# A change to a kernel

A Trainium2 kernel in Tile for eight cores. Each change is traced through the code before it is run; then its result is given, and at the end why.

## The inputs

From the reference program:

~~~python
D_MODEL = 1024
BATCH = 1
SEQ = 256
DEPTH = 2
CHUNK = 64
N_A = DEPTH // 2
N_B = DEPTH - N_A
D_FF = 2816
GMLP_WIDTH = 4 * D_MODEL
GMLP_HALF = GMLP_WIDTH // 2
GMLP_WINDOW = 128
GMLP_GROUPS = 8
GMLP_GROUP_DIM = GMLP_HALF // GMLP_GROUPS
N_HEADS = 16
HEAD_DIM = D_MODEL // N_HEADS
LEFT_CHUNKS = 8
BAND = (LEFT_CHUNKS + 1) * CHUNK
LEFT_PAD = LEFT_CHUNKS * CHUNK
MAX_REL = 4 * CHUNK
N_REL = (CHUNK - 1) + MAX_REL + 1
ALPHA = (2.0 * DEPTH) ** 0.25
BETA = (8.0 * DEPTH) ** -0.25
LN_EPS = 1e-5
N_MOD = 9
kernel_name = "hybrid_gmlp_yoco_chunk_attention_encoder"
_drawn_inputs = setup_float32
def setup_float32(seed: int = 0) -> dict:
    key = jax.random.key(0)
    ks = jax.random.split(key, 24)
    D = D_MODEL
    f32 = jnp.float32
    nrm = lambda k, shape: jax.random.normal(k, shape, dtype=f32)
    v_scale = jnp.concatenate([jnp.ones((D,), f32), jnp.full((D,), BETA, f32)])
    return {
        "x": nrm(ks[0], (BATCH, SEQ, D)),
        "c": nrm(ks[1], (BATCH, D)),
        "w_ada": nrm(ks[2], (DEPTH, D, N_MOD * D)) * (0.1 * D ** -0.5),
        "b_ada": nrm(ks[3], (DEPTH, N_MOD * D)) * 0.01,
        "ln_g": 1.0 + 0.01 * nrm(ks[4], (DEPTH, 3, D)),
        "ln_b": 0.01 * nrm(ks[5], (DEPTH, 3, D)),
        "ffn_gu": nrm(ks[6], (DEPTH, 2, D, 2 * D_FF)) * D ** -0.5,
        "ffn_down": nrm(ks[7], (DEPTH, 2, D_FF, D)) * (BETA * D_FF ** -0.5),
        "gmlp_w_in": nrm(ks[8], (N_A, D, GMLP_WIDTH)) * D ** -0.5,
        "gmlp_b_in": 0.01 * nrm(ks[9], (N_A, GMLP_WIDTH)),
        "gmlp_ln_g": 1.0 + 0.01 * nrm(ks[10], (N_A, GMLP_HALF)),
        "gmlp_ln_b": 0.01 * nrm(ks[11], (N_A, GMLP_HALF)),
        "gmlp_w_s": nrm(ks[12], (N_A, GMLP_GROUPS, GMLP_WINDOW, GMLP_WINDOW)) * (0.5 * GMLP_WINDOW ** -0.5),
        "gmlp_b_s": 1.0 + 0.01 * nrm(ks[13], (N_A, GMLP_GROUPS, GMLP_WINDOW)),
        "gmlp_w_out": nrm(ks[14], (N_A, GMLP_HALF, D)) * (BETA * GMLP_HALF ** -0.5),
        "w_ada_kv": nrm(ks[15], (D, 2 * D)) * (0.1 * D ** -0.5),
        "b_ada_kv": 0.01 * nrm(ks[16], (2 * D,)),
        "w_kv": nrm(ks[17], (D, 2 * D)) * D ** -0.5 * v_scale[None, :],
        "attn_w_q": nrm(ks[18], (N_B, D, D)) * D ** -0.5,
        "attn_rel_bias": 0.5 * nrm(ks[19], (N_B, N_HEADS, N_REL)),
        "attn_w_o": nrm(ks[20], (N_B, D, D)) * (BETA * D ** -0.5),
    }
def setup_float32(seed=0):
    import zlib
    import numpy as np
    out = dict(_drawn_inputs(seed))
    spreads = {}
    factors = {'b_ada': 8.0,
     'gmlp_b_in': 8.0,
     'gmlp_ln_g': 64.0,
     'gmlp_ln_b': 64.0,
     'gmlp_b_s': 54.774,
     'w_ada_kv': 5.077,
     'b_ada_kv': 27.216,
     'attn_rel_bias': 4.599}
    for name, (base, spread) in spreads.items():
        noise = np.random.default_rng([zlib.crc32(name.encode()), seed]).standard_normal(out[name].shape)
        drawn = base * np.exp(spread * noise) if base else spread * noise
        out[name] = __import__('jax').numpy.asarray(drawn.astype(out[name].dtype))
    for name, factor in factors.items():
        out[name] = (out[name] * factor).astype(out[name].dtype)
    return out
def setup_inputs():
    return {k: jnp.asarray(v).astype(jnp.bfloat16) for k, v in setup_float32(0).items()}
~~~

## The kernel

This version passes the check below. Parts that the changes do not touch are left out, as marked.

~~~python
import concourse.bass as bass
from concourse import mybir
F32 = mybir.dt.float32
BF16 = mybir.dt.bfloat16
ALU = mybir.AluOpType
ACT = mybir.ActivationFunctionType
AX = mybir.AxisListType
C8 = ("core_a", "core_b", "hbm")
ALPHA = (2.0 * 2) ** 0.25
EPS = 1e-5
FC = (128, 128, 96)
FF = 352
OUTSTANDING = 3
WARM = (0, 0, 0)
def input_shard_spec():
    return {
        "ffn_down": (None, None, C8, None),
        "gmlp_ln_g": (None, C8),
        "gmlp_ln_b": (None, C8),
        "gmlp_w_s": (None, C8, None, None),
        "gmlp_b_s": (None, C8, None),
        "gmlp_w_out": (None, C8, None),
        "attn_w_q": (None, None, C8),
        "attn_rel_bias": (None, C8, None),
        "attn_w_o": (None, C8, None),
    }
def kernel(tc, ins, outs):
    nc = tc.nc
    out = outs[0]
    G = [list(range(8))]
    with tc.sbuf_pool(name="sb", bufs=1) as sb, tc.sbuf_pool(name="wk", bufs=2) as wk, tc.psum_pool(
        name="pa", bufs=4
    ) as pa, tc.psum_pool(name="pb", bufs=3) as pb, tc.psum_pool(name="pw", bufs=1) as pw:
        cnt = [0]
        def T(shape, dt, name="t"):
            cnt[0] += 1
            return sb.tile(shape, dt, name=f"{name}_{cnt[0]}")
        def R(shape, dt, slot):
            return sb.tile(shape, dt, name="slot_" + slot)
        def K(shape, dt, name):
            return wk.tile(shape, dt, name="k_" + name)
        def P():
            return pa.tile([128, 512], F32, name="mm")
        def PS():
            return pb.tile([128, 512], F32, name="st")
        queue = []
        def dma(out, in_):
            i = nc.sync.dma_start(out=out, in_=in_)
            if len(queue) >= OUTSTANDING:
                tc.add_manual_dep(
                    i.ins,
                    queue[-OUTSTANDING].ins.name,
                    mybir.DependencyInfo(mybir.DependencyClass.Sync, mybir.DependencyReason.DATA),
                    reason="pace",
                )
            queue.append(i)
            if later:
                o, a = later.pop(0)
                nc.sync.dma_start(out=o, in_=a)
            return i
        later = []
        def small(out, in_):
            later.append((out, in_))
        def rows(dst, r, ap, n):
            small(dst[r : r + n, :], ap.rearrange("(q p) -> q p", p=128))
# ... lines 66 to 89 left out
        def load_gu(l, i):
            wg = R([128, 8, 2, FF], BF16, "ada2" if l + i == 2 else f"gu{l}{i}")
            src = ins["ffn_gu"][l, i].rearrange("(k p) n -> p k n", p=128)
            for k in range(0, 8, 4):
                for t in range(2):
                    dma(wg[:, k : k + 4, t, :], src[:, k : k + 4, bass.ds(pid * FF + t * 2816, FF)])
            return wg
        def load_dn(l, i):
            wd = R([128, 3, 1024], BF16, "ada1" if l + i == 2 else f"dn{l}{i}")
            dsrc = ins["ffn_down"][l, i]
            for c in range(3):
                dma(wd[0 : FC[c], c, :], dsrc[c * 128 : c * 128 + FC[c]])
            return wd
        WG, WD = {}, {}
        WG[0, 0] = load_gu(0, 0)
        ada1 = R([128, 8, 7, 128], BF16, "ada1")
        v = ada1[:].rearrange("p k q n -> p k (q n)")
        for k in range(0, 8, 4):
            dma(v[:, k : k + 4, 0:384], w_ada[0][:, k : k + 4, bass.ds(pid * 384 + 2048, 384)])
        WD[0, 0] = load_dn(0, 0)
        w_in = T([128, 8, 2, 256], BF16, "win")
        src = ins["gmlp_w_in"][0].rearrange("(k p) n -> p k n", p=128)
        for k in range(0, 8, 4):
            for t in range(2):
                dma(w_in[:, k : k + 4, t, :], src[:, k : k + 4, bass.ds(pid * 256 + t * 2048, 256)])
        binv = T([128, 256], BF16, "binv")
        small(binv[:], ins["gmlp_b_in"][0][bass.ds(pid * 256 + 2048, 256)].unsqueeze(0).broadcast_to([128, 256]))
        ws = T([128, 128], BF16, "ws")
        small(ws[:], ins["gmlp_w_s"][0, 0])
# ... lines 119 to 126 left out
        w_out = T([128, 2, 1024], BF16, "wout")
# ... lines 128 to 130 left out
        WD[0, 1] = load_dn(0, 1)
# ... lines 132 to 136 left out
        WD[1, 0] = load_dn(1, 0)
# ... lines 138 to 155 left out
        w_o = R([128, 1, 1024], BF16, "ada0")
# ... lines 157 to 164 left out
        ident = T([128, 128], BF16, "ident")
# ... lines 166 to 183 left out
        nc.vector.memset(eps2[:, 1:2], 0.0)
        def table(func):
            nc.scalar.activation(dummy[:], nhalf[:], func)
        plan = {}
        def X(name, shape, dt):
            plan[name] = T(shape, dt, "rx")
# ... lines 190 to 194 left out
        for h in range(2):
            X(("zk", h), [128, 8, 128], BF16)
            X(("vst", h), [128, 8, 2], F32)
            for n in range(6):
                if n < 2:
                    X(("y", n, h), [128, 8, 131], BF16)
                    X(("z", n, h), [128, 8, 128], BF16)
                else:
                    plan["y", n, h] = plan["y", n - 2, h]
                    plan["z", n, h] = plan["z", n - 2, h]
                X(("q", n, h), [128, 8, 2], F32)
        names = list(plan)
        ET = mybir.EngineType
        order = tc.manual_schedule(engines={ET.PE, ET.Activation, ET.DVE})
        with tc.collective(replica_groups=G, shared_outs=[plan[n][:] for n in names], sems=len(names)) as cc, order:
            sem = dict(zip(names, cc.sems))
            def bcast(name, src):
                dst = plan[name]
                cc.remote_dma_broadcast_einops(dst[:], src, remote_sem=sem[name], repeat="R p f -> S p R f")
                cc.wait_inc(sem[name], 16, acquire=[dst[:]])
                return dst
            def a2a(name, src):
                dst = plan[name]
                cc.remote_dma_broadcast_einops(dst[:], src, remote_sem=sem[name], rearrange="R P S F -> S P R F")
                cc.wait_inc(sem[name], 16, acquire=[dst[:]])
                return dst
            pr = pb.tile([128, 128], BF16, name="st")
            nc.tensor.transpose(pr[:, 0:10], ra[0:10, :], ident[0:10, 0:10])
            ca = T([128, 8], BF16, "ca")
            nc.scalar.activation(ca[:], pr[:, 0:8], ACT.Silu)
            b0 = T([128, 2], F32, "b0")
            nc.vector.tensor_copy(b0[:], pr[:, 8:10])
            sx = T([128, 2], F32, "sx")
            junk = T([128, 1024], BF16, "junk")
            for h in range(2):
                nc.scalar.activation(junk[:], xt[:, h, :], ACT.Copy, scale=ALPHA / 8, accum_out=sx[:, h : h + 1])
            scratch = pw.tile([128, 512], F32, name="scratch")
            wsrc = T([128, 512], BF16, "wsrc")
            nc.vector.memset(wsrc[:], 0.0)
            def warm(n):
                for _ in range(n):
                    nc.tensor.matmul(scratch[:], lhsT=ident[:], rhs=wsrc[:], start=True, stop=True)
            def modmm(ps, o0, w, nq, q0=0):
                for q in range(nq):
                    for k in range(8):
                        nc.tensor.matmul(ps[:, o0 + q : o0 + q + 1], lhsT=w[:, k, (q0 + q) * 128 : (q0 + q + 1) * 128], rhs=ca[:, k : k + 1],
                                         start=k == 0, stop=k == 7)
            psx = []
            def transpose_x(h):
                ps = [pa.tile([128, 4, 128], BF16, name="mm") for _ in range(2)]
                for k in range(8):
                    nc.tensor.transpose(ps[k // 4][:, k % 4, :], xt[:, h, k * 128 : (k + 1) * 128], ident[:])
                psx.append(ps)
            xo = T([128, 2, 128], BF16, "xo")
            transpose_x(0)
            transpose_x(1)
            ps = PS()
            modmm(ps, 0, ada0, 2)
            m0 = T([128, 2], F32, "m0")
            nc.vector.tensor_tensor(m0[:], ps[:, 0:2], b0[:], ALU.add)
# ... lines 255 to 263 left out
            def modulate(h):
                for k in range(4):
                    nc.vector.tensor_scalar(h0[h][:, k, :], psx[h][0][:, k, :], M0[:, 8 + k : 9 + k], M0[:, k : k + 1], ALU.mult, ALU.add)
                    c = 4 + k
                    nc.scalar.activation(h0[h][:, c, :], psx[h][1][:, k, :], ACT.Identity, scale=M0[:, 8 + c : 9 + c], bias=M0[:, c : c + 1])
            def own_x():
                nc.vector.tensor_copy(xo[:], xt[:, :, bass.ds(pidv * 128, 128)])
                for h in range(2):
                    p = PS()
                    nc.tensor.matmul(p[:, 0:128], lhsT=xo[:, h, :], rhs=ident[:], start=True, stop=True)
                    nc.vector.tensor_scalar(ax[h][:], p[:, 0:128], ALPHA, None, ALU.mult)
            MOD = T([128, 18, 8], F32, "MOD")
# ... lines 276 to 278 left out
            SB = T([128, 6], F32, "SB")
            lg = cv[:, 0:48].rearrange("p (n c) -> p n c", c=8)
            lb = cv[:, 48:96].rearrange("p (n c) -> p n c", c=8)
            A, B, GB = {}, {}, {}
            def vectors():
                pc = pb.tile([128, 128], BF16, name="st")
# ... lines 285 to 297 left out
            def mods(group):
                w, q0, nq, c0, m0_ = {"A": (ada1, 0, 3, 96, 0), "B": (ada1, 3, 4, 99, 3), "C": (ada2, 0, 3, 105, 9),
                                      "D": (ada2, 3, 6, 108, 12)}[group]
                ps = PS()
                modmm(ps, 0, w[:].rearrange("p k q n -> p k (q n)"), nq, q0)
                ntot = nq
                if group == "B":
                    modmm(ps, 4, vkv, 2)
                    ntot = 6
                ms = T([128, ntot], F32, "ms")
                nc.vector.tensor_tensor(ms[:], ps[:, 0:ntot], cv[:, c0 : c0 + ntot], ALU.add)
                r = bcast("mod" + group, ms[:])
                def rest():
                    nc.vector.tensor_copy(MOD[:, m0_ : m0_ + nq, :].rearrange("p m c -> p (m c)").rearrange("p (r q) -> p r q", r=8), r[:, :, 0:nq])
                    if group == "B":
                        nc.vector.tensor_copy(MOD[:, 7:9, :].rearrange("p m c -> p (m c)").rearrange("p (r q) -> p r q", r=8), r[:, :, 4:6])
                    cl = {"A": [(0, 0, 1)], "B": [(1, 1, 4), ("kv", 2, 7)], "C": [(2, 2, 9)], "D": [(3, 3, 12), (4, 4, 15)]}[group]
                    for key, n, j in cl:
                        a = T([128, 1], F32, "A")
                        b = T([128, 8], F32, "B")
                        b16 = T([128, 8], BF16, "B16")
                        nc.vector.scalar_tensor_tensor(a[:], MOD[:, j + 1, bass.ds(pidv, 1)], 1.0, lg[:, n, bass.ds(pidv, 1)], ALU.add, ALU.mult)
                        nc.vector.scalar_tensor_tensor(b[:], MOD[:, j + 1, :], 1.0, lb[:, n, :], ALU.add, ALU.mult)
                        nc.vector.tensor_tensor(b16[:], b[:], MOD[:, j, :], ALU.add)
                        A[key], B[key] = a, b16
                return rest
            done = set()
            def scaled_ax(n, h):
                if (n, h) in done:
                    return
                done.add((n, h))
                nc.scalar.activation(axA[h][:], ax[h][:], ACT.Copy, scale=A[n][:])
                if n == 2:
                    nc.scalar.activation(axK[h][:], ax[h][:], ACT.Copy, scale=A["kv"][:])
            def gates(n, nk, w, rows_):
                j = {0: 0, 1: 3, 2: 6, 3: 11, 4: 14, 5: 17}[n]
                f = 1.0 if n in (1, 4) else 0.5
                g16 = K([128, 8], BF16, "g16")
                nc.vector.tensor_scalar(g16[:], MOD[:, j, :], f, f, ALU.mult, ALU.add)
                gb = K([128, 1024], BF16, "gb")
                for q in range(2):
                    pg = PS()
                    for d in range(4):
                        k = q * 4 + d
                        nc.tensor.matmul(pg[:, d * 128 : (d + 1) * 128], lhsT=g16[:, k : k + 1].broadcast_to([128, 128]), rhs=ident[:],
                                         start=True, stop=True)
                    nc.scalar.activation(gb[:, q * 512 : (q + 1) * 512], pg[:], ACT.Copy)
                if n > 0:
                    for c in range(nk):
                        m = rows_[c]
                        nc.vector.tensor_tensor(w[0:m, c, 512:1024], w[0:m, c, 512:1024], gb[0:m, 512:1024], ALU.mult)
                GB[n] = gb
            BIAS = {}
            def prep_ffn(key, l, i):
                wg = WG[l, i]
                ps = PS()
                for t in range(2):
                    for c in range(3):
                        w = FC[c]
                        for k in range(8):
                            nc.tensor.matmul(ps[0:w, t * 3 + c : t * 3 + c + 1], lhsT=wg[:, k, t, c * 128 : c * 128 + w],
                                             rhs=B[key][:, k : k + 1], start=k == 0, stop=k == 7)
                bi = T([128, 6], F32, "bi")
                nc.vector.tensor_copy(bi[:].rearrange("p (t c) -> p t c", t=2)[:, :, 0:2], ps[:, 0:6].rearrange("p (t c) -> p t c", t=2)[:, :, 0:2])
                nc.vector.tensor_copy(bi[0:96].rearrange("p (t c) -> p t c", t=2)[:, :, 2:3], ps[0:96, 0:6].rearrange("p (t c) -> p t c", t=2)[:, :, 2:3])
                BIAS[l, i] = bi
            def rstd(n, qr):
                v = K([128, 2], F32, "v1")
                nc.vector.reduce_sum(v[:], qr[:].rearrange("p r s -> p s r"), axis=AX.X)
                r = K([128, 1], F32, "r1")
                nc.gpsimd.tensor_tensor(r[:], v[:, 0:1], nhalf[:], ALU.pow)
                return r, v
            def start_st(n, r, v):
                st = K([128, 3], F32, "st3")
                nc.scalar.activation(st[:, 2:3], v[:, 1:2], ACT.Identity, scale=r[:], bias=SB[:, n : n + 1])
                return st
            def rstd_bc(r):
                pr = PS()
                nc.tensor.matmul(pr[:, 0:128], lhsT=r[:].broadcast_to([128, 128]), rhs=identf[:], start=True, stop=True)
                rbt = K([128, 128], F32, "rbt")
                nc.vector.tensor_copy(rbt[:], pr[:, 0:128])
                return rbt
            def residual(n, h, z, rbt):
                xn = K([128, 128], F32, "xn")
                nc.vector.scalar_tensor_tensor(xn[:], z[:], own[:, n : n + 1], rbt[:], ALU.mult, ALU.mult)
                nc.scalar.activation(ax[h][:], xn[:], ACT.Identity, bias=own[:, 6 + n : 7 + n])
                if n + 1 in A and (n + 1 != 2 or "kv" in A):
                    scaled_ax(n + 1, h)
            def finish(n, h, st, nk, lhs, rhs):
                warm(WARM[1])
                pd = [P(), P()]
                for c in range(nk):
                    for q in range(2):
                        nc.tensor.matmul(pd[q][:], lhsT=lhs(c), rhs=rhs(c, q), start=c == 0, stop=c == nk - 1)
                yield
                ys = K([128, 8, 131], BF16, "ys")
                gb = GB[n]
                pv = [p[:].rearrange("p (a b) -> p a b", a=4) for p in pd]
                gv = gb[:].rearrange("p (a b) -> p a b", a=8)
                nc.vector.scalar_tensor_tensor(ys[:, 0:4, 0:128], pv[0], 1.0, gv[:, 0:4], ALU.mult, ALU.mult, accum_out=st[:, 0:1])
                if n == 0:
                    nc.vector.scalar_tensor_tensor(ys[:, 4:8, 0:128], pv[1], 1.0, gv[:, 4:8], ALU.mult, ALU.mult, accum_out=st[:, 1:2])
                else:
                    nc.scalar.activation(ys[:, 4:8, 0:128], pv[1], ACT.Copy, accum_out=st[:, 1:2])
                nc.vector.tensor_copy(ys[:, :, 128:131], st[:].unsqueeze(1).broadcast_to([128, 8, 3]))
                yr = a2a(("y", n, h), ys[:])
                yield
                warm(WARM[0])
                py = PS()
                nm = K([128, 1], BF16, "nm")
                with nc.allow_low_precision("mean"):
                    nc.vector.reduce_sum(nm[:], yr[:, :, 128:131], axis=AX.XY)
                for r in range(8):
                    nc.tensor.matmul(py[:, 0:128], lhsT=yr[:, r, 0:128], rhs=ident[:], start=r == 0, stop=False)
                nc.tensor.matmul(py[:, 0:128], lhsT=nm[:].broadcast_to([128, 128]), rhs=identm[:], start=False, stop=True)
                yield
                scaled_ax(n, h)
                zs = K([128, 128], BF16, "zs")
                nc.vector.scalar_tensor_tensor(zs[:], py[:, 0:128], A[n][:], axA[h][:], ALU.mult, ALU.add)
                zr = bcast(("z", n, h), zs[:])
                yield
                z = K([128, 128], BF16, "z")
                nc.vector.tensor_tensor(z[:], py[:, 0:128], ax[h][:], ALU.add)
                z2 = K([128, 128], BF16, "z2")
                nc.vector.tensor_tensor(z2[:], z[:], z[:], ALU.mult)
                pq = PS()
                nc.tensor.matmul(pq[:, 1:2], lhsT=z[:], rhs=ga16[:, n : n + 1], start=True, stop=True)
                nc.tensor.matmul(pq[:, 0:1], lhsT=z2[:], rhs=mean16[:], start=True, stop=True)
                sq = K([128, 2], F32, "sq")
                nc.vector.tensor_tensor(sq[:], pq[:, 0:2], eps2[:], ALU.add)
                qr = bcast(("q", n, h), sq[:])
                if n == 2:
                    zk = K([128, 128], BF16, "zk")
                    nc.vector.scalar_tensor_tensor(zk[:], py[:, 0:128], A["kv"][:], axK[h][:], ALU.mult, ALU.add)
                    at["zk", h] = bcast(("zk", h), zk[:])
                yield
                return z, zr, qr
            def ffn(n, l, i, h, z, zr, qr):
                wg, wd = WG[l, i], WD[l, i]
                act = K([128, 3, 128], BF16, "act")
                if n > 0:
                    r, v = rstd(n - 1, qr)
                def mm(c):
                    w = FC[c]
                    pg = P()
                    for t in range(2):
                        for k in range(8):
                            nc.tensor.matmul(pg[0:w, t * 128 : (t + 1) * 128], lhsT=wg[:, k, t, c * 128 : c * 128 + w], rhs=zr[:, k, :],
                                             start=k == 0, stop=k == 7)
                    return pg
                sg, t2 = {}, {}
                def epi1(c, pg):
                    w = FC[c]
                    sg[c] = K([128, 128], F32, "sg")
                    if n == 0:
                        t2[c] = pg[:, 128:256]
                        nc.scalar.activation(sg[c][0:w, :], pg[0:w, 0:128], ACT.Silu)
                    else:
                        t = K([128, 2, 128], F32, "t2")
                        nc.vector.tensor_tensor(t[0:w], pg[0:w, 0:256].rearrange("p (a b) -> p a b", a=2),
                                                rbt[0:w].unsqueeze(1).broadcast_to([w, 2, 128]), ALU.mult)
                        nc.scalar.activation(sg[c][0:w, :], t[0:w, 0, :], ACT.Silu, bias=BIAS[l, i][0:w, c : c + 1])
                        t2[c] = t[:, 1, :]
                def epi2(c):
                    w = FC[c]
                    if n == 0:
                        nc.vector.tensor_tensor(act[0:w, c, :], t2[c][0:w], sg[c][0:w, :], ALU.mult)
                    else:
                        nc.vector.scalar_tensor_tensor(act[0:w, c, :], t2[c][0:w], BIAS[l, i][0:w, 3 + c : 4 + c], sg[c][0:w, :], ALU.add, ALU.mult)
                warm(WARM[2])
                pg = [mm(0), mm(1)]
                if n > 0:
                    rbt = rstd_bc(r)
                epi1(0, pg[0])
                epi1(1, pg[1])
                yield
                pg.append(mm(2))
                yield
                epi2(0)
                epi2(1)
                yield
                epi1(2, pg[2])
                if n > 0:
                    st = start_st(n - 1, r, v)
                else:
                    st = K([128, 3], F32, "st3")
                    nc.scalar.activation(st[:, 2:3], sx[:, h : h + 1], ACT.Copy)
                yield
                epi2(2)
                if n > 0:
                    if n == 3:
                        at["r", h], at["rbt", h] = r, rbt
                    residual(n - 1, h, z, rbt)
                yield
                return (yield from finish(n, h, st, 3, lambda c: act[0 : FC[c], c, :], lambda c, q: wd[0 : FC[c], c, q * 512 : (q + 1) * 512]))
            gm = {}
            def prep_gmlp():
                pt = pb.tile([128, 128], BF16, name="st")
                nc.tensor.transpose(pt[:], ws[:], ident[:])
                wsT = T([128, 128], BF16, "wsT")
                nc.vector.tensor_copy(wsT[:], pt[:])
                nc.vector.memset(wsT[64:128, 0:64], 0.0)
                gm["wsT"] = wsT
                ps = PS()
                nc.tensor.matmul(ps[:, 0:128], lhsT=on16[:], rhs=wsT[:], start=True, stop=True)
                E = T([128, 2, 128], F32, "E")
                for t in range(2):
                    nc.vector.scalar_tensor_tensor(E[:, t, :], ps[:, 0:128], cv[:, 118 + t : 119 + t], bsb[:], ALU.mult, ALU.add)
                gm["E"] = E
            def prep_gmlp2():
                Bb = B[0]
                ps = PS()
                for t in range(2):
                    for k in range(8):
                        nc.tensor.matmul(ps[:, t : t + 1], lhsT=w_in[:, k, 0, t * 128 : (t + 1) * 128], rhs=Bb[:, k : k + 1],
                                         start=k == 0, stop=k == 7)
                bu = T([128, 2], F32, "bu")
                nc.vector.tensor_tensor(bu[:], ps[:, 0:2], cv[:, 114:116], ALU.add)
                pv = PS()
                for k in range(8):
                    nc.tensor.matmul(pv[:, 0:256], lhsT=Bb[:, k : k + 1].broadcast_to([128, 128]), rhs=w_in[:, k, 1, :], start=k == 0, stop=k == 7)
                bv = T([128, 256], F32, "bv")
                nc.vector.tensor_tensor(bv[:], pv[:, 0:256], binv[:], ALU.add)
                gm["bu"], gm["bv"] = bu, bv
            def gmlp(h, z, zr, qr):
# ... lines 523 to 536 left out
                for t in range(2):
                    for k in range(8):
                        nc.tensor.matmul(pu[:, t * 128 : (t + 1) * 128], lhsT=w_in[:, k, 0, t * 128 : (t + 1) * 128], rhs=zr[:, k, :],
                                         start=k == 0, stop=k == 7)
                yield
                nc.vector.tensor_tensor(u[:], pu[:, 0:256].rearrange("p (a b) -> p a b", a=2), rbt[:].unsqueeze(1).broadcast_to([128, 2, 128]), ALU.mult)
                for t in range(2):
                    nc.scalar.activation(u[:, t, :], u[:, t, :], ACT.Gelu, bias=gm["bu"][:, t : t + 1])
                yield
                yield
                residual(0, h, z, rbt)
                st = start_st(0, rr, v1)
                yield
                s2 = K([128, 2], F32, "s2")
                nc.vector.reduce_sum(s2[:], sa[:].rearrange("p r s -> p s r"), axis=AX.X)
                var = K([128, 1], F32, "var")
                nc.vector.scalar_tensor_tensor(var[:], s2[:, 0:1], -1.0 / 2048, s2[:, 0:1], ALU.mult, ALU.mult)
                nc.vector.tensor_scalar(var[:], var[:], s2[:, 1:2], 0.0, ALU.add, ALU.max)
                nc.vector.tensor_scalar(var[:], var[:], 1.0 / 2048, EPS, ALU.mult, ALU.add)
                r = K([128, 1], F32, "vr")
                nc.gpsimd.tensor_tensor(r[:], var[:], nhalf[:], ALU.pow)
                mv = K([128, 1], F32, "mv")
                nc.vector.tensor_scalar(mv[:], s2[:, 0:1], 1.0 / 2048, None, ALU.mult)
                vn = K([128, 256], BF16, "vn")
                nc.vector.tensor_scalar(vn[:], v[:], mv[:], r[:], ALU.subtract, ALU.mult)
                us = K([128, 2, 128], BF16, "us")
                pss = P()
                for t in range(2):
                    nc.tensor.matmul(pss[:, t * 128 : (t + 1) * 128], lhsT=vn[:, t * 128 : (t + 1) * 128], rhs=gm["wsT"][:], start=True, stop=True)
                s1 = K([128, 2, 128], F32, "s1")
                for t in range(2):
                    nc.vector.scalar_tensor_tensor(s1[:, t, :], pss[:, t * 128 : (t + 1) * 128], cv[:, 116 + t : 117 + t], gm["E"][:, t, :], ALU.mult, ALU.add)
                nc.vector.tensor_tensor(us[:], s1[:], u[:], ALU.mult)
                yield
                return (yield from finish(1, h, st, 2, lambda c: us[:, c, :], lambda c, q: w_out[:, c, q * 512 : (q + 1) * 512]))
            kT = [T([128, 128], BF16, "kT") for _ in range(2)]
            vt = [T([128, 128], BF16, "vt") for _ in range(2)]
            at = {}
            def prep_kv():
                Bb = B["kv"]
                ps = PS()
                for k in range(8):
                    nc.tensor.matmul(ps[:, 0:1], lhsT=w_kv[:, k, 0, :], rhs=Bb[:, k : k + 1], start=k == 0, stop=k == 7)
                bk = T([128, 1], F32, "bk")
                nc.vector.tensor_copy(bk[:], ps[:, 0:1])
                pv = PS()
                for k in range(8):
                    nc.tensor.matmul(pv[:, 0:128], lhsT=Bb[:, k : k + 1].broadcast_to([128, 128]), rhs=w_kv[:, k, 1, :], start=k == 0, stop=k == 7)
                bv = T([128, 128], F32, "bvv")
                nc.vector.tensor_copy(bv[:], pv[:, 0:128])
                at["bk"], at["bv"] = bk, bv
            def kv(h):
                zr, rr, rbt = at["zk", h], at["r", h], at["rbt", h]
                pk = P()
                for k in range(8):
                    nc.tensor.matmul(pk[:, 0:128], lhsT=w_kv[:, k, 0, :], rhs=zr[:, k, :], start=k == 0, stop=k == 7)
                for k in range(8):
                    nc.tensor.matmul(pk[:, 128:256], lhsT=zr[:, k, :], rhs=w_kv[:, k, 1, :], start=k == 0, stop=k == 7)
                kk = K([128, 128], F32, "kk")
                nc.vector.tensor_tensor(kk[:], pk[:, 0:128], rbt[:], ALU.mult)
                nc.scalar.activation(kT[h][:], kk[:], ACT.Identity, bias=at["bk"][:])
                nc.vector.scalar_tensor_tensor(vt[h][:], pk[:, 128:256], rr[:], at["bv"][:], ALU.mult, ALU.add)
            def prep_q():
                Bb = B[3]
                ps = PS()
                for k in range(8):
                    nc.tensor.matmul(ps[:, 0:1], lhsT=w_q[:, k, :], rhs=Bb[:, k : k + 1], start=k == 0, stop=k == 7)
                bq = T([128, 1], F32, "bq")
                nc.vector.tensor_scalar(bq[:], ps[:, 0:1], 0.125, None, ALU.mult)
                at["bq"] = bq
            def attn(h, z, zr, qr):
# ... lines 608 to 640 left out
                for e in range(2):
                    t = K([128, 2, 128], BF16, "pT")
                    pp = pa.tile([128, nb, 128], BF16, name="mm")
# ... lines 644 to 646 left out
                    nc.vector.reciprocal(sm[e][:], sm[e][:])
                    pT.append(t)
                yield
                po = PS()
                for e in range(2):
                    es = slice(e * 64, e * 64 + 64)
# ... lines 653 to 655 left out
                for e in range(2):
                    es = slice(e * 64, e * 64 + 64)
                    nc.vector.tensor_scalar(o[:, es], po[:, es], sm[e][:], None, ALU.mult)
                yield
                pt = pb.tile([128, 128], BF16, name="st")
                nc.tensor.transpose(pt[:], o[:], ident[:])
                oT = K([128, 128], BF16, "oT")
                nc.vector.tensor_copy(oT[:], pt[:])
                residual(3, h, z, rbt)
                yield
                return (yield from finish(4, h, st, 1, lambda c: oT[:], lambda c, q: w_o[:, 0, q * 512 : (q + 1) * 512]))
            def final(h, z, zr, qr):
                r, v = rstd(5, qr)
                pf = pa.tile([128, 8, 128], BF16, name="mm")
                for k in range(8):
                    nc.tensor.transpose(pf[:, k, :], zr[:, k, :], ident[:])
                o = K([128, 1024], BF16, "out")
                pv = pf[:].rearrange("p a b -> p (a b)")
                nc.vector.scalar_tensor_tensor(o[:, 0:512], pv[:, 0:512], r[:], bb[:, 0:512], ALU.mult, ALU.add)
                nc.sync.dma_start(out=out[0, h * 128 : (h + 1) * 128, 0:512], in_=o[:, 0:512])
                o2 = K([128, 512], F32, "o2")
                nc.scalar.activation(o2[:], pv[:, 512:1024], ACT.Copy, scale=r[:])
                nc.vector.tensor_tensor(o[:, 512:1024], o2[:], bb[:, 512:1024], ALU.add)
                nc.sync.dma_start(out=out[0, h * 128 : (h + 1) * 128, 512:1024], in_=o[:, 512:1024])
                yield
            def stream(h):
                s = yield from ffn(0, 0, 0, h, None, h0[h], None)
                s = yield from gmlp(h, *s)
                s = yield from ffn(2, 0, 1, h, *s)
                s = yield from ffn(3, 1, 0, h, *s)
                s = yield from attn(h, *s)
                s = yield from ffn(5, 1, 1, h, *s)
                yield from final(h, *s)
            S = [stream(0), stream(1)]
            rest = {}
            def a():
                next(S[0])
            def b():
                next(S[1])
            def m(g):
                rest[g] = mods(g)
            def gate_ffn(n, l, i):
                gates(n, 3, WD[l, i], FC)
            def window(x, y, mid=(), end=()):
                y()
                y()
                for f in mid:
                    f()
                x()
                x()
                y()
                x()
                y()
                x()
                y()
                x()
                for f in end:
                    f()
            modulate(0)
# ... lines 715 to 724 left out
            a()
            rest["A"]()
            gate_ffn(0, 0, 0)
            a()
            b()
            b()
            b()
            b()
            a()
            a()
            a()
            b()
            b()
            prep_gmlp()
            prep_gmlp2()
            table(ACT.Gelu)
            a()
            a()
            b()
            a()
            b()
            m("B")
            a()
            b()
            a()
            rest["B"]()
            gates(1, 2, w_out, (128, 128))
            window(b, a, mid=[lambda: prep_ffn(1, 0, 1), lambda: gate_ffn(2, 0, 1)], end=[lambda: table(ACT.Silu)])
            window(a, b, end=[lambda: m("C")])
            window(b, a, mid=[lambda: rest["C"](), lambda: prep_ffn(2, 1, 0), lambda: gate_ffn(3, 1, 0)])
            window(a, b, mid=[prep_kv], end=[lambda: m("D"), lambda: kv(0)])
            WG[1, 1] = load_gu(1, 1)
            WD[1, 1] = load_dn(1, 1)
            window(b, a, mid=[lambda: rest["D"](), prep_q, lambda: gates(4, 1, w_o, (128,))], end=[lambda: kv(1), lambda: table(ACT.Exp)])
            window(a, b)
            window(b, a, mid=[lambda: prep_ffn(4, 1, 1), lambda: gate_ffn(5, 1, 1)], end=[lambda: table(ACT.Silu)])
            window(a, b)
            window(b, a)
            a()
            b()
            b()
            b()
# ... lines 767 to 770 left out
~~~

## The check

Each version is built for the chip and then run in the instruction-level simulator with its race detector on. The run must end, and the outputs must be finite and agree with the reference within bounds. A version can fail by a data race, a semaphore race, a deadlock, NaN or inf, wrong values, a read of memory that it has not written, or a refusal by the build. The simulator fills memory that was never written with NaN and refuses most reads of bytes that still belong to an earlier tile. Tile gives a tile its slot at its first write; tiles of one tag take their slots in the order in which the code first writes them, while other ready work may be reordered; a deadlock over slots is found when the kernel is built.

## Change 1, to the kernel above

~~~diff
--- before.py
+++ after.py
@@ -8,7 +8,7 @@
 C8 = ("core_a", "core_b", "hbm")
 ALPHA = (2.0 * 2) ** 0.25
 EPS = 1e-5
-FC = (128, 128, 96)
+CS = (0, 128, 224)
 FF = 352
 OUTSTANDING = 3
 WARM = (0, 0, 0)
@@ -97,8 +97,10 @@
         def load_dn(l, i):
             wd = R([128, 3, 1024], BF16, "ada1" if l + i == 2 else f"dn{l}{i}")
             dsrc = ins["ffn_down"][l, i]
-            for c in range(3):
-                dma(wd[0 : FC[c], c, :], dsrc[c * 128 : c * 128 + FC[c]])
+            nc.gpsimd.memset(wd[0:32, 2, :], 0.0)
+            for c in range(2):
+                dma(wd[:, c, :], dsrc[c * 128 : c * 128 + 128])
+            dma(wd[32:128, 2, :], dsrc[256:352])
             return wd
         WG, WD = {}, {}
         WG[0, 0] = load_gu(0, 0)
@@ -205,7 +207,7 @@
                 X(("q", n, h), [128, 8, 2], F32)
         names = list(plan)
         ET = mybir.EngineType
-        order = tc.manual_schedule(engines={ET.PE, ET.Activation, ET.DVE})
+        order = tc.manual_schedule(engines={ET.PE, ET.Activation, ET.DVE, ET.Pool})
         with tc.collective(replica_groups=G, shared_outs=[plan[n][:] for n in names], sems=len(names)) as cc, order:
             sem = dict(zip(names, cc.sems))
             def bcast(name, src):
@@ -329,38 +331,46 @@
                 nc.scalar.activation(axA[h][:], ax[h][:], ACT.Copy, scale=A[n][:])
                 if n == 2:
                     nc.scalar.activation(axK[h][:], ax[h][:], ACT.Copy, scale=A["kv"][:])
-            def gates(n, nk, w, rows_):
+            def gates(n, nk, w):
                 j = {0: 0, 1: 3, 2: 6, 3: 11, 4: 14, 5: 17}[n]
                 f = 1.0 if n in (1, 4) else 0.5
                 g16 = K([128, 8], BF16, "g16")
                 nc.vector.tensor_scalar(g16[:], MOD[:, j, :], f, f, ALU.mult, ALU.add)
                 gb = K([128, 1024], BF16, "gb")
-                for q in range(2):
+                GB[n] = gb
+                def part(q):
                     pg = PS()
                     for d in range(4):
                         k = q * 4 + d
                         nc.tensor.matmul(pg[:, d * 128 : (d + 1) * 128], lhsT=g16[:, k : k + 1].broadcast_to([128, 128]), rhs=ident[:],
                                          start=True, stop=True)
-                    nc.scalar.activation(gb[:, q * 512 : (q + 1) * 512], pg[:], ACT.Copy)
-                if n > 0:
-                    for c in range(nk):
-                        m = rows_[c]
-                        nc.vector.tensor_tensor(w[0:m, c, 512:1024], w[0:m, c, 512:1024], gb[0:m, 512:1024], ALU.mult)
-                GB[n] = gb
+                    return lambda: nc.scalar.activation(gb[:, q * 512 : (q + 1) * 512], pg[:], ACT.Copy)
+                if n == 0:
+                    part(0)()
+                    part(1)()
+                    return
+                late.append(part(1))
+                late.append(part(0))
+                def fold(c):
+                    nc.vector.tensor_tensor(w[:, c, 512:1024], w[:, c, 512:1024], gb[:, 512:1024], ALU.mult)
+                for c in range(nk):
+                    late.append(lambda c=c: fold(c))
             BIAS = {}
             def prep_ffn(key, l, i):
                 wg = WG[l, i]
                 ps = PS()
                 for t in range(2):
                     for c in range(3):
-                        w = FC[c]
                         for k in range(8):
-                            nc.tensor.matmul(ps[0:w, t * 3 + c : t * 3 + c + 1], lhsT=wg[:, k, t, c * 128 : c * 128 + w],
+                            nc.tensor.matmul(ps[:, t * 3 + c : t * 3 + c + 1], lhsT=wg[:, k, t, CS[c] : CS[c] + 128],
                                              rhs=B[key][:, k : k + 1], start=k == 0, stop=k == 7)
                 bi = T([128, 6], F32, "bi")
-                nc.vector.tensor_copy(bi[:].rearrange("p (t c) -> p t c", t=2)[:, :, 0:2], ps[:, 0:6].rearrange("p (t c) -> p t c", t=2)[:, :, 0:2])
-                nc.vector.tensor_copy(bi[0:96].rearrange("p (t c) -> p t c", t=2)[:, :, 2:3], ps[0:96, 0:6].rearrange("p (t c) -> p t c", t=2)[:, :, 2:3])
                 BIAS[l, i] = bi
+                late.append(lambda: nc.vector.tensor_copy(bi[:], ps[:, 0:6]))
+            late = []
+            def flush():
+                while late:
+                    late.pop(0)()
             def rstd(n, qr):
                 v = K([128, 2], F32, "v1")
                 nc.vector.reduce_sum(v[:], qr[:].rearrange("p r s -> p s r"), axis=AX.X)
@@ -383,7 +393,7 @@
                 nc.scalar.activation(ax[h][:], xn[:], ACT.Identity, bias=own[:, 6 + n : 7 + n])
                 if n + 1 in A and (n + 1 != 2 or "kv" in A):
                     scaled_ax(n + 1, h)
-            def finish(n, h, st, nk, lhs, rhs):
+            def finish(n, h, st, nk, lhs, rhs, post):
                 warm(WARM[1])
                 pd = [P(), P()]
                 for c in range(nk):
@@ -401,6 +411,7 @@
                     nc.scalar.activation(ys[:, 4:8, 0:128], pv[1], ACT.Copy, accum_out=st[:, 1:2])
                 nc.vector.tensor_copy(ys[:, :, 128:131], st[:].unsqueeze(1).broadcast_to([128, 8, 3]))
                 yr = a2a(("y", n, h), ys[:])
+                post()
                 yield
                 warm(WARM[0])
                 py = PS()
@@ -438,32 +449,29 @@
                 if n > 0:
                     r, v = rstd(n - 1, qr)
                 def mm(c):
-                    w = FC[c]
                     pg = P()
                     for t in range(2):
                         for k in range(8):
-                            nc.tensor.matmul(pg[0:w, t * 128 : (t + 1) * 128], lhsT=wg[:, k, t, c * 128 : c * 128 + w], rhs=zr[:, k, :],
+                            nc.tensor.matmul(pg[:, t * 128 : (t + 1) * 128], lhsT=wg[:, k, t, CS[c] : CS[c] + 128], rhs=zr[:, k, :],
                                              start=k == 0, stop=k == 7)
                     return pg
                 sg, t2 = {}, {}
                 def epi1(c, pg):
-                    w = FC[c]
                     sg[c] = K([128, 128], F32, "sg")
                     if n == 0:
                         t2[c] = pg[:, 128:256]
-                        nc.scalar.activation(sg[c][0:w, :], pg[0:w, 0:128], ACT.Silu)
+                        nc.scalar.activation(sg[c][:], pg[:, 0:128], ACT.Silu)
                     else:
                         t = K([128, 2, 128], F32, "t2")
-                        nc.vector.tensor_tensor(t[0:w], pg[0:w, 0:256].rearrange("p (a b) -> p a b", a=2),
-                                                rbt[0:w].unsqueeze(1).broadcast_to([w, 2, 128]), ALU.mult)
-                        nc.scalar.activation(sg[c][0:w, :], t[0:w, 0, :], ACT.Silu, bias=BIAS[l, i][0:w, c : c + 1])
+                        nc.vector.tensor_tensor(t[:], pg[:, 0:256].rearrange("p (a b) -> p a b", a=2),
+                                                rbt[:].unsqueeze(1).broadcast_to([128, 2, 128]), ALU.mult)
+                        nc.scalar.activation(sg[c][:], t[:, 0, :], ACT.Silu, bias=BIAS[l, i][:, c : c + 1])
                         t2[c] = t[:, 1, :]
                 def epi2(c):
-                    w = FC[c]
                     if n == 0:
-                        nc.vector.tensor_tensor(act[0:w, c, :], t2[c][0:w], sg[c][0:w, :], ALU.mult)
+                        nc.vector.tensor_tensor(act[:, c, :], t2[c], sg[c][:], ALU.mult)
                     else:
-                        nc.vector.scalar_tensor_tensor(act[0:w, c, :], t2[c][0:w], BIAS[l, i][0:w, 3 + c : 4 + c], sg[c][0:w, :], ALU.add, ALU.mult)
+                        nc.vector.scalar_tensor_tensor(act[:, c, :], t2[c], BIAS[l, i][:, 3 + c : 4 + c], sg[c][:], ALU.add, ALU.mult)
                 warm(WARM[2])
                 pg = [mm(0), mm(1)]
                 if n > 0:
@@ -487,9 +495,9 @@
                 if n > 0:
                     if n == 3:
                         at["r", h], at["rbt", h] = r, rbt
-                    residual(n - 1, h, z, rbt)
-                yield
-                return (yield from finish(n, h, st, 3, lambda c: act[0 : FC[c], c, :], lambda c, q: wd[0 : FC[c], c, q * 512 : (q + 1) * 512]))
+                yield
+                return (yield from finish(n, h, st, 3, lambda c: act[:, c, :], lambda c, q: wd[:, c, q * 512 : (q + 1) * 512],
+                                          lambda: residual(n - 1, h, z, rbt) if n > 0 else None))
             gm = {}
             def prep_gmlp():
                 pt = pb.tile([128, 128], BF16, name="st")
@@ -544,7 +552,6 @@
                     nc.scalar.activation(u[:, t, :], u[:, t, :], ACT.Gelu, bias=gm["bu"][:, t : t + 1])
                 yield
                 yield
-                residual(0, h, z, rbt)
                 st = start_st(0, rr, v1)
                 yield
                 s2 = K([128, 2], F32, "s2")
@@ -568,7 +575,8 @@
                     nc.vector.scalar_tensor_tensor(s1[:, t, :], pss[:, t * 128 : (t + 1) * 128], cv[:, 116 + t : 117 + t], gm["E"][:, t, :], ALU.mult, ALU.add)
                 nc.vector.tensor_tensor(us[:], s1[:], u[:], ALU.mult)
                 yield
-                return (yield from finish(1, h, st, 2, lambda c: us[:, c, :], lambda c, q: w_out[:, c, q * 512 : (q + 1) * 512]))
+                return (yield from finish(1, h, st, 2, lambda c: us[:, c, :], lambda c, q: w_out[:, c, q * 512 : (q + 1) * 512],
+                                          lambda: residual(0, h, z, rbt)))
             kT = [T([128, 128], BF16, "kT") for _ in range(2)]
             vt = [T([128, 128], BF16, "vt") for _ in range(2)]
             at = {}
@@ -661,9 +669,9 @@
                 nc.tensor.transpose(pt[:], o[:], ident[:])
                 oT = K([128, 128], BF16, "oT")
                 nc.vector.tensor_copy(oT[:], pt[:])
-                residual(3, h, z, rbt)
-                yield
-                return (yield from finish(4, h, st, 1, lambda c: oT[:], lambda c, q: w_o[:, 0, q * 512 : (q + 1) * 512]))
+                yield
+                return (yield from finish(4, h, st, 1, lambda c: oT[:], lambda c, q: w_o[:, 0, q * 512 : (q + 1) * 512],
+                                          lambda: residual(3, h, z, rbt)))
             def final(h, z, zr, qr):
                 r, v = rstd(5, qr)
                 pf = pa.tile([128, 8, 128], BF16, name="mm")
@@ -695,17 +703,20 @@
             def m(g):
                 rest[g] = mods(g)
             def gate_ffn(n, l, i):
-                gates(n, 3, WD[l, i], FC)
-            def window(x, y, mid=(), end=()):
+                gates(n, 3, WD[l, i])
+            def window(x, y, mid=(), gap=(), end=()):
                 y()
                 y()
+                flush()
                 for f in mid:
                     f()
                 x()
                 x()
                 y()
+                y()
                 x()
-                y()
+                for f in gap:
+                    f()
                 x()
                 y()
                 x()
@@ -733,31 +744,20 @@
             a()
             a()
             a()
-            b()
-            b()
             prep_gmlp()
             prep_gmlp2()
             table(ACT.Gelu)
-            a()
-            a()
-            b()
-            a()
-            b()
-            m("B")
-            a()
-            b()
-            a()
-            rest["B"]()
-            gates(1, 2, w_out, (128, 128))
-            window(b, a, mid=[lambda: prep_ffn(1, 0, 1), lambda: gate_ffn(2, 0, 1)], end=[lambda: table(ACT.Silu)])
-            window(a, b, end=[lambda: m("C")])
-            window(b, a, mid=[lambda: rest["C"](), lambda: prep_ffn(2, 1, 0), lambda: gate_ffn(3, 1, 0)])
-            window(a, b, mid=[prep_kv], end=[lambda: m("D"), lambda: kv(0)])
+            window(a, b, gap=[lambda: m("B")], end=[lambda: rest["B"](), lambda: gates(1, 2, w_out)])
+            flush()
+            window(b, a, gap=[lambda: prep_ffn(1, 0, 1), lambda: gate_ffn(2, 0, 1)], end=[lambda: table(ACT.Silu)])
+            window(a, b, gap=[lambda: m("C")])
+            window(b, a, mid=[lambda: rest["C"]()], gap=[lambda: prep_ffn(2, 1, 0), lambda: gate_ffn(3, 1, 0)])
+            window(a, b, gap=[prep_kv], end=[lambda: m("D"), lambda: kv(0)])
             WG[1, 1] = load_gu(1, 1)
             WD[1, 1] = load_dn(1, 1)
-            window(b, a, mid=[lambda: rest["D"](), prep_q, lambda: gates(4, 1, w_o, (128,))], end=[lambda: kv(1), lambda: table(ACT.Exp)])
-            window(a, b)
-            window(b, a, mid=[lambda: prep_ffn(4, 1, 1), lambda: gate_ffn(5, 1, 1)], end=[lambda: table(ACT.Silu)])
+            window(b, a, mid=[lambda: rest["D"]()], gap=[prep_q, lambda: gates(4, 1, w_o)], end=[lambda: kv(1), lambda: table(ACT.Exp)])
+            window(a, b, gap=[lambda: prep_ffn(4, 1, 1)])
+            window(b, a, gap=[lambda: gate_ffn(5, 1, 1)], end=[lambda: table(ACT.Silu)])
             window(a, b)
             window(b, a)
             a()
~~~

### Trace

1. Hunks in order.
 - `CS = (0, 128, 224)` replaces `FC`; chunk 2 becomes FF columns 224..351.
 - `load_dn`: a gpsimd memset of `wd[0:32, 2, :]`; rows 256..351 go to partitions 32..127.
 - `ET.Pool` joins the manual order.
 - `gates`: matmuls at once into two `PS()` tiles; for n > 0 the ACT copies and folds are queued in `late`.
 - `prep_ffn`: `ps` stays open until a queued copy of six columns; `flush` empties `late`.
 - `finish` takes `post`, run after the `y` a2a; `residual` moves there.
 - ffn operands become 128 partitions wide.
 - `window`: `flush` after two `y()`, new x/y order, a `gap` list.
 - Main sequence: the hand-unrolled part becomes `window(a, b, ...)`; preparations move to `gap`.

2. Chunk 2 arithmetic. `CS[2] + 128` = 352 = FF, in bounds. Partition p of chunk 2 is FF column 224+p, so p = 0..31 repeats columns 224..255 of chunk 1. In the down product these meet `wd[0:32, 2, :]`, which is zero; p = 32 is column 256, the first row of `dsrc[256:352]`. Each FF column counts once. The fold multiplies zero by a finite gate. Values hold.

3. Who writes the new partitions? `ps`, `pg`, `sg`, `t`, `act` and `bi` are now written on all 128 partitions by the same widened instructions. `wd` is written by memset on 0..31 and DMA on 32..127, disjoint. The memset is into SBUF, which GpSimd can write. For `WD[1, 1]` the slot "ada1" was last read by mods "A" and "B", both earlier in the code. Pool in program order therefore meets no later wait there.

4. `post` order. In `finish`, stage 7 runs `post()`; stage 9's `zs` reads `axA[h]` and stage 10's `z` reads `ax[h]`. `residual` writes `ax[h]`, and `scaled_ax` when the next A exists. Otherwise stage 9's own `scaled_ax(n, h)` writes it. For n = 0, `post` does nothing, which matches the old condition `n > 0`. Bytes are written before they are read.

5. Stage counts. `ffn` has five yields before `finish`, and `finish` has five: 6 = `pd` matmuls, 7 = `ys`, 8 = `py`, 9 = `zs`, 10 = `z` and `pq`. The printed part of `gmlp` also shows five yields before `finish`. The old unrolled sequence b b, a a b a b, m, a b a equals the old `window(a, b)` order, with b in its second half and a entering gmlp. `kv(0)` after the fourth later window needs `at["r", 0]`, set in stage 5 of ffn 3, and that agrees. So x runs stages 1..5 and y runs 6..10. The new order is y6 y7 flush mid x1 x2 y8 y9 x3 gap x4 y10 x5 end.

6. First window, `window(a, b, gap=[m("B")], end=[rest, gates(1)])`. `mods` takes one `PS()` and drains it through `ms` at once. `gates(1, 2, w_out)` holds two `PS()` tiles, and the explicit `flush()` follows directly. Three slots (`name="pb", bufs=3`) suffice here.

7. Second window, `window(b, a, gap=[prep_ffn(1, 0, 1), gate_ffn(2, 0, 1)])`: how many "st" slots are open? Stage y8 wrote `py`, still to be read by y10's `z`. In the gap `prep_ffn` writes `ps`, whose only reader is the lambda in `late`. `gates` then calls `part(1)` and `part(0)`: the argument of `late.append(part(1))` is evaluated at once, so both `pg` tiles are written now and their only readers are again in `late`. That makes four tiles for three slots.

8. Is `part(0)` already stuck? It waits for `py` to be released, by `z = py + ax[h]` on DVE in y10. DVE reaches that after `g16` and x4's work. Here x is gmlp, whose x4 is `start_st` on ACT; its inputs come from x1..x3, whose PE work precedes the gap. Thus PE waits, DVE reads `py`, and the slot comes free. No cycle here; a stall only.

9. y10 next. It does `pq = PS()` and writes it with `nc.tensor.matmul(pq[:, 1:2], ...)`. The three slots now belong to `ps`, `pg` of `part(1)` and `pg` of `part(0)`. None can be released before its `late` lambda runs. Where is the next `flush`? After x5, `table(ACT.Silu)`, and then y6 and y7 of `window(a, b, gap=[m("C")])`. No other call to `flush` lies between.

10. Can a queued reader overtake? PE, ACT and DVE are under `manual_schedule`, so their instructions keep the code's order.
 - The `bi` copy is on DVE behind y10's `sq`, which reads `pq`.
 - The two gate copies are on ACT behind y7's `ys[:, 4:8, 0:128]` copy for n = 1, which reads `pv[1]`. That comes from y6's matmuls, behind `pq` on PE.
 So `pq` waits for a slot, a slot waits for a gate copy or the `bi` copy, and each of those waits for work behind `pq`. The cycle closes on every schedule.

11. Could another tag or bank serve? `py` and `pq` both come from `PS()`, tag "st" in `pb`. `pa` has 4 banks and `pw` 1, so 4+3+1 = 8 banks fill PSUM and nothing spare exists. The `py` slot went to `part(0)`, whose first write comes earlier in the code than `pq`'s.

12. Remaining places. The fourth window (`rest["C"]` in mid; `prep_ffn(2, 1, 0)` and `gate_ffn(3, 1, 0)` in the gap) repeats the same count of three held tiles. `prep_q` with `gates(4)` holds only two, as `prep_q` drains itself, so `pq` would fit. `prep_ffn(4)` alone holds one; `gate_ffn(5)` alone holds two. `attn`'s left-out lines do not bear on the second window. The left-out start of `gmlp` (523 to 536) fits the count of step 5 with no further yield.

13. Weighing. Overlapped chunks, zeroed rows, moved residuals and the Pool order all close. The slot cycle in the second window is certain, since three pending `late` tiles fill the three "st" slots before `pq`. Slot cycles are found while the kernel is built, before any value is computed. The forecast is a deadlock.

Verdict before the run: it deadlocks (chance of passing: 5 in 100).

### Result

The version deadlocked.

~~~text
concourse.bass_interp.DeadlockException: Deadlock detected!
Tile slot_ada2_1598 (needed by I-1599, InstDMACopy from kernel.py::48) is waiting for a slot of tag 'slot_ada2' (without tag= or offset=, a tile's tag is its name) of pool 'sb' (bufs=1); all of that tag's slots are held by slot_ada2_178.
Tile st_989 (needed by I-990, InstMatmult from kernel.py::435) is waiting for a slot of tag 'st' (without tag= or offset=, a tile's tag is its name) of pool 'pb' (bufs=3); all of that tag's slots are held by st_920, st_973, st_978.
If the tiles on a line above must be live at the same time, raise bufs= for their tag or give some of them another tag.
Core 0, ins I-991, InstMatmult from kernel.py::436 deadlocked waiting for instruction I-990, InstMatmult from kernel.py::435 to start in instruction I-991
Core 0, ins I-993, InstTensorTensor from kernel.py::438 deadlocked waiting for instruction I-991, InstMatmult from kernel.py::436 to complete in instruction I-993
Core 0, ins I-993, InstTensorTensor from kernel.py::438 deadlocked waiting for instruction I-990, InstMatmult from kernel.py::435 to complete in instruction I-993
Core 0, ins I-994, InstRemoteDMABroadcastHostgenTriggerAnt from kernel.py::215 deadlocked waiting for instruction I-993, InstTensorTensor from kernel.py::438 to complete in instruction I-994
Core 0, ins I-995, InstRemoteWaitInc from kernel.py::216 deadlocked waiting for instruction I-994, InstRemoteDMABroadcastHostgenTriggerAnt from kernel.py::215 to complete in instruction I-995
Core 0, ins I-997, InstTensorReduce from kernel.py::558 deadlocked waiting for instruction I-993, InstTensorTensor from kernel.py::438 to start in instruction I-997
Core 0, ins I-999, InstTensorScalarPtr from kernel.py::560 deadlocked waiting for instruction I-997, InstTensorReduce from kernel.py::558 to complete in instruction I-999
[cut]
~~~

## Trying a fix

Steps 7, 9 and 10 found it: `st_989` is `pq` (I-990), and `st_920`, `st_973`, `st_978` are `ps`, `part(1)`, `part(0)`. The `slot_ada2` line follows from the stalled PE. The queued readers must come before x4, whose `po` in `attn` meets the same shortage beside `gate_ffn(5)`.

~~~diff
--- before.py
+++ after.py
@@ -718,4 +718,5 @@
                 for f in gap:
                     f()
+                flush()
                 x()
                 y()
~~~

After the gap `py`, `ps` and `part(1)` fill the three slots; the `bi` copy, ahead of x4 and y10 on DVE, frees one for `part(0)`, and the ACT copies free two more. Then `po` or `pq` fits. Every "gb" tile reuses a slot whose last `ys` reader is earlier in the code, so two suffice. The earlier folds wait for ACT, besides the memset and DMAs that fill `w`. What remains is the left-out lines of `gmlp` and `attn`, and a value fault that the deadlock hid. Chance of passing: 84 in 100.

The patched version passed the check.

The pass confirms that the earlier `flush()` cures the deadlock; the patched version was not run on a chip. It gives up the deferral of queued readers past x4, y10 and x5, although the slots did not call for that in the `prep_q` and `prep_ffn(4, 1, 1)` gaps. "Every "gb" tile reuses a slot" is false: those of n = 0 and n = 1 are the first in two slots. That `po` stands at x4 rests on left-out `attn` lines. That the queued readers "must come before x4" is not shown either: beside `gate_ffn(5)` they include the two gate copies on ACT, and the printed readers of `po` are on DVE, so copies queued after x4 would wait for `po` only if a left-out ACT instruction does.

## Why change 1 failed

A PSUM slot is free only when its tile's last reader has run, and a closure in `late` reads nothing until it is called. On engines held to code order, the call must therefore place the reader where it does not stand behind work that itself waits for the slot. It may stand later in the code than the write that needs the slot, as the `bi` copy does for `part(0)` in the patched version. The rule comes from the code's `manual_schedule` and the message. Before the change, `gates` and `prep_ffn` copied each `PS()` tile out at once, so none stayed open across `pq`.

On a chip. The build stops while the instructions are being ordered, so no program exists and nothing reaches a chip.

The trace in hindsight. Steps 7 to 10 decided it. Step 12 is false where it says the fourth window "repeats the same count of three held tiles": there stream a is in `finish` for n = 2, and `zk` reads `py[:, 0:128]` after `sq`, so `z` does not free `py`. Four tiles are wanted before `pq`, and the cycle would already close at `part(0)` (not run alone). In the patched version the `bi` copy frees the slot for `part(0)`, and the gate copies free those for `pq`.

Step 12 also passes over `po` beside `gate_ffn(5)`. If `attn` has five yields before `finish`, x4 writes `po` while `py` and the two `pg` tiles hold the slots, and `z`, which frees `py`, is behind `po`'s readers on DVE. In change 1 the two gate copies are no help, since they stand on ACT behind a later `ys` copy that needs PE work behind `po`.

The overlapped chunks, moved residuals and Pool order were first tested as values by the patched version, which passed with them together.

To carry over. When a change defers the copies out of PSUM tiles, count per tag every tile still unread at each new first write, including one like `py` held by a late reader, and check whether the deferred readers queue behind that write on in-order engines.
